# A change to a kernel

A Trainium2 kernel in raw Bass. Each change is traced through the code before it is run; then its result is given, and at the end why.

## The inputs

From the reference program:

~~~python
D_MODEL = 1024
BATCH = 1
SEQ = 1024
DEPTH = 2
HEAD_DIM = 64
N_MIXERS = 4
HEADS_PER_MIXER = D_MODEL // (N_MIXERS * HEAD_DIM)
GROUP_WIDTH = HEADS_PER_MIXER * HEAD_DIM
MIX_WIDTH = N_MIXERS * GROUP_WIDTH
BLOCK = 128
NORM_EPS = 1e-6
MLA_Q_RANK = 192
MLA_KV_RANK = 128
MLA_NOPE = 32
MLA_ROPE = 32
MLA_V = HEAD_DIM
ROPE_BASE = 10000.0
DILATED_PAIRS = ((128, 1), (512, 4), (2048, 16))
DIL_ALIGN = BLOCK * 16
SWA_WINDOW = 128
SWA_KV_HEADS = 2
SWA_GROUP = HEADS_PER_MIXER // SWA_KV_HEADS
N_GROUPS = 4
EXPERTS_PER_GROUP = 8
N_EXPERTS = N_GROUPS * EXPERTS_PER_GROUP
TOP_K = 2
D_EXPERT = 256
EXPERT_BLOCK = 128
IN_SPLITS = (MLA_Q_RANK, MLA_KV_RANK, MLA_ROPE, 3 * GROUP_WIDTH, 3 * GROUP_WIDTH, HEADS_PER_MIXER, GROUP_WIDTH, 2 * SWA_KV_HEADS * HEAD_DIM)
IN_WIDTH = sum(IN_SPLITS)
kernel_name = 'hybrid_headgroup_mla_dilated_fox_swa_hmoe'
_drawn_inputs = setup_inputs
def setup_inputs(seed: int = 0) -> dict:
    key = jax.random.key(seed)
    ks = jax.random.split(key, 20)
    def nrm(k, shape, scale):
        return jax.random.normal(k, shape, jnp.float32) * scale
    def gain(k, shape):
        return 1.0 + 0.02 * jax.random.normal(k, shape, jnp.float32)
    H = HEADS_PER_MIXER
    return {
        'x': nrm(ks[0], (BATCH, SEQ, D_MODEL), 1.0),
        'norm1_g': gain(ks[1], (DEPTH, D_MODEL)),
        'w_in': nrm(ks[2], (DEPTH, D_MODEL, IN_WIDTH), D_MODEL ** -0.5),
        'mla_gcq': gain(ks[3], (DEPTH, MLA_Q_RANK)),
        'mla_gckv': gain(ks[4], (DEPTH, MLA_KV_RANK)),
        'mla_wuq': nrm(ks[5], (DEPTH, MLA_Q_RANK, H * (MLA_NOPE + MLA_ROPE)), MLA_Q_RANK ** -0.5),
        'mla_wukv': nrm(ks[6], (DEPTH, MLA_KV_RANK, H * (MLA_NOPE + MLA_V)), MLA_KV_RANK ** -0.5),
        'qk_gq': gain(ks[7], (DEPTH, N_MIXERS, HEAD_DIM)),
        'qk_gk': gain(ks[8], (DEPTH, N_MIXERS, HEAD_DIM)),
        'fox_bf': 2.0 + 0.5 * jax.random.normal(ks[9], (DEPTH, H), jnp.float32),
        'sink': nrm(ks[10], (DEPTH, H), 0.5),
        'w_o': nrm(ks[11], (DEPTH, MIX_WIDTH, D_MODEL), 0.5 * MIX_WIDTH ** -0.5),
        'norm2_g': gain(ks[12], (DEPTH, D_MODEL)),
        'w_rg': nrm(ks[13], (DEPTH, D_MODEL, N_GROUPS), D_MODEL ** -0.5),
        'b_rg': nrm(ks[14], (DEPTH, N_GROUPS), 0.01),
        'w_re': nrm(ks[15], (DEPTH, D_MODEL, N_EXPERTS), D_MODEL ** -0.5),
        'b_re': nrm(ks[16], (DEPTH, N_EXPERTS), 0.01),
        'w1': nrm(ks[17], (DEPTH, N_EXPERTS, D_MODEL, D_EXPERT), D_MODEL ** -0.5),
        'w3': nrm(ks[18], (DEPTH, N_EXPERTS, D_MODEL, D_EXPERT), D_MODEL ** -0.5),
        'w2': nrm(ks[19], (DEPTH, N_EXPERTS, D_EXPERT, D_MODEL), D_EXPERT ** -0.5),
    }
def setup_inputs(seed=0):
    import zlib
    import numpy as np
    out = dict(_drawn_inputs(seed))
    spreads = {}
    factors = {'norm1_g': 2.763,
     'mla_gcq': 6.918,
     'mla_gckv': 5.742,
     'qk_gq': 3.596,
     'qk_gk': 4.575,
     'sink': 8.0}
    for name, (base, spread) in spreads.items():
        noise = np.random.default_rng([zlib.crc32(name.encode()), seed]).standard_normal(out[name].shape)
        drawn = base * np.exp(spread * noise) if base else spread * noise
        out[name] = jnp.asarray(drawn.astype(out[name].dtype))
    for name, factor in factors.items():
        out[name] = (out[name] * factor).astype(out[name].dtype)
    return out
~~~

## The kernel

This version passes the check below. Parts that the changes do not touch are left out, as marked.

~~~python
import itertools
from contextlib import ExitStack
import concourse.bass as bass
from concourse import mybir
ALU = mybir.AluOpType
ACT = mybir.ActivationFunctionType
AX = mybir.AxisListType
F32 = mybir.dt.float32
I32 = mybir.dt.int32
U32 = mybir.dt.uint32
P = 128
EPS = 1e-6
NEG = -1e30
HD = 64
HEADS = 4
MIXERS = 4
# ... lines 17 to 20 left out
CHUNKS = (352, 384, 384, 384, 388, 512)
# ... lines 22 to 26 left out
        self.sem, self.per_pass = sem, per_pass
    def at(self, done, k):
        return done * self.per_pass + k
def trunk(nc, ins, consts, scratch, out):
    x_in = ins["x"]
    _, SEQ, D = x_in.shape
    L = ins["w_o"].shape[0]
    NT = SEQ // P
    KT = D // P
    E = ins["w1"].shape[1]
    F = ins["w1"].shape[3]
    NG = ins["w_rg"].shape[2]
# ... lines 39 to 41 left out
    coff = [sum(CHUNKS[:c]) for c in range(len(CHUNKS))]
# ... lines 43 to 48 left out
    with ctx:
# ... lines 50 to 54 left out
        r_win = sb("r_win", [P, KT * W1D])
# ... lines 56 to 59 left out
        ident, ones, upto, before = (fixed[:, n * P:(n + 1) * P] for n in range(4))
        iota = fixed[:, 4 * P:5 * P]
        after = itertools.accumulate((5 * P, NT * NROPE, 1, 2 * NT, 1, 1))
        cos_sin, pick, targets, key_col, expert_col = (fixed[:, a:b] for a, b in itertools.pairwise(after))
        cos_sin = cos_sin.rearrange("p (a t c) -> p a t c", a=2, t=NT)
        extra = sb("extra", [P, 4096])
# ... lines 66 to 88 left out
        s.KT = KT
        s.NT = NT
# ... lines 91 to 93 left out
        s.coff = coff
        s.counted = counted
        s.r_win = r_win
# ... lines 97 to 123 left out
        s.D = D
# ... lines 125 to 134 left out
        s.before = before
# ... lines 136 to 164 left out
        s.extra = extra
# ... lines 166 to 169 left out
        attend_sems = attend_signals(s)
# ... lines 171 to 177 left out
        s.attend_sems = attend_sems
# ... lines 179 to 181 left out
        for layer in range(L):
# ... lines 183 to 194 left out
def keep_busy(pe, s, bank, count, cols=512):
    for _ in range(count):
        pe.matmul(bank[:, 0:cols], s.ident, s.filler[:, 0:cols], start=True, stop=True)
def bcast(ap, shape):
    return ap.to_broadcast(shape)
# ... lines 200 to 207 left out
def load_w_in(sp, s, g, layer, chunks=range(len(CHUNKS))):
# ... lines 209 to 213 left out
    sig = s.counted
    NT = s.NT
# ... lines 216 to 228 left out
    g.mm = sig("projected", 6 * NT)
# ... lines 230 to 242 left out
    g.sc = sig("heads_scaled", 4 * NT)
# ... lines 244 to 247 left out
    half = s.NT // 2
# ... lines 249 to 257 left out
    for n, (a, b, place) in enumerate(y_places(s, t)):
        sp.dma_start(place, s.y_dram[(n // 2 * s.NT + t) * P:(n // 2 * s.NT + t + 1) * P, a:b]).then_inc(
            g.x[t % 2].sem, 16)
def project(nc, s, g, layer, block):
    P_, NT, KT = P, s.NT, s.KT
    D = s.D
    x_t = [s.r_tile[:, j * 1024:(j + 1) * 1024] for j in range(2)]
# ... lines 265 to 276 left out
    bk = s.banks
# ... lines 278 to 283 left out
    def blockfn(block):
# ... lines 285 to 452 left out
        def _(dve):
# ... lines 454 to 462 left out
            def evac_x(i, j):
# ... lines 464 to 472 left out
                for half in range(2):
                    to = uT[j][:, 4 * half:4 * half + 4, :]
# ... lines 475 to 480 left out
            def sum_squares(after, out, squares):
                dve.wait_ge(g.sq.sem, after)
                nc.vector.tensor_reduce(out, squares.rearrange("p (h c) -> p h c", c=HD), AX.X,
                                        ALU.add).then_inc(g.red.sem, 1)
# ... lines 485 to 543 left out
        def _(pool):
# ... lines 545 to 550 left out
            def scale(t, m):
                n = 8 if m < 3 else 6
                heads = pm[m][:, t, 0:HD * n].rearrange("p (h c) -> p h c", c=HD)
                nc.gpsimd.tensor_tensor(heads, heads, bcast(s.rs[:, t, 8 * m:8 * m + n].unsqueeze(2), [P, n, HD]),
                                        ALU.mult).then_inc(g.sc.sem, 1)
            def rotate(t):
# ... lines 557 to 561 left out
                x1, x2 = hv[:, :, 32:48], hv[:, :, 48:64]
# ... lines 563 to 568 left out
                nc.gpsimd.tensor_tensor(x1, rot[:, 0], rot[:, 1], ALU.subtract).then_inc(g.rope.sem, 1)
                nc.gpsimd.tensor_tensor(x2, rot[:, 2], rot[:, 3], ALU.add).then_inc(g.rope.sem, 1)
            for t in range(NT):
                last = t == NT - 1
# ... lines 573 to 593 left out
PAIRS = MIXERS * HEADS // 2
# ... lines 595 to 605 left out
        self.bank, self.at = bank, at
class Step:
    def __init__(self, i, pair, k, blocks, last):
        self.i, self.pair, self.k, self.last = i, pair, k, last
# ... lines 610 to 612 left out
        self.items, at = [], 0
# ... lines 614 to 618 left out
        self.both = any(x.nk > 512 for x in self.items)
# ... lines 620 to 658 left out
    sig = s.counted
    NT = s.NT
# ... lines 661 to 671 left out
    g.wo = sig("w_o_loaded", 16)
# ... lines 673 to 688 left out
    g.nm = sig("heads_normalised", 2 * PAIRS)
    return g
def attend(nc, s, g, layer, block):
    NT, SEQ = s.NT, s.SEQ
    HALF = NT // 2
    bk, pm = s.banks, s.pm
# ... lines 695 to 701 left out
    weights = cut(6144, 2048, 3)
# ... lines 703 to 715 left out
    s.w_o = s.r_proj[:, 0:8192].rearrange("p (k n) -> p k n", k=8)
# ... lines 717 to 738 left out
        sem = g.ra if who == "a" else g.rv
# ... lines 740 to 745 left out
    def spread_denominators(sp, pair, half):
# ... lines 747 to 751 left out
        if n >= 2:
            sp.wait_ge(g.nm.sem, g.nm.at(layer, n - 1))
# ... lines 754 to 756 left out
    def normalise(pool, pair, half):
        n = 2 * pair + half
        mine = mixT[:, 2 * MIXER_OF[pair // 2] + pair % 2, HALF * half:HALF * (half + 1), :]
        pool.wait_ge(g.on.sem, g.on.at(layer, n + 1))
        pool.wait_ge(g.dr[n % 2].sem, g.dr[n % 2].at(layer, 32 * (n // 2 + 1)))
        nc.gpsimd.tensor_tensor(mine, mine, spread_to(n).rearrange("p (t n) -> p t n", n=P),
                                ALU.mult).then_inc(g.nm.sem, 1)
    s.spread_denominators, s.normalise = spread_denominators, normalise
    @block.sync
    def _(sp):
# ... lines 767 to 774 left out
        for st in steps:
# ... lines 776 to 781 left out
            if st.k == 0 and st.pair == 4:
                sp.wait_ge(g.pv.sem, g.pv.at(layer, last_of(3)))
                sp.dma_start(s.w_o, s.ins["w_o"][layer].rearrange("(k p) n -> p k n", p=P)).then_inc(g.wo.sem, 16)
# ... lines 785 to 796 left out
    def _(pe):
# ... lines 798 to 802 left out
        def transpose_heads(pair, q):
            a, half = q // 2, q % 2
            m, x = MIXER_OF[pair // 2], pair % 2
            pe.wait_ge(gp.sc.sem, gp.sc.at(layer, 4 * (NT - 1) + (4, 1, 2, 3)[m]))
            bank = take("qk", (pair, q))
# ... lines 808 to 817 left out
        def sum_fox():
            bank = take("fox", 0)
# ... lines 820 to 829 left out
        def turn_cum():
            bank = take("cum", 0)
            pe.wait_ge(g.rv.sem, g.rv.at(layer, emptied(ring_at["fox", 0], "v")))
            pe.transpose(bank[0:NT * HEADS, 0:P], cum.rearrange("p t h -> p (t h)"), s.ident[:, :]).then_inc(g.tp.sem, 1)
        def turn_denominators(pair, half):
            bank = take("norm", (pair, half))
            pe.wait_ge(g.rd.sem, g.rd.at(layer, 2 * pair + half + 1))
            pe.transpose(bank[0:2 * HALF, 0:P], rden[:, 2 * (pair % 2) + half, :], s.ident[:, :]).then_inc(g.tp.sem, 1)
        def logits(st):
# ... lines 839 to 845 left out
            for n, qb in enumerate(st.qbs):
                two = st.items[2 * n:2 * n + 2]
                at, nk = two[0].kb0 * P, two[0].nk
                for c in range(0, nk, 512):
                    cw = min(512, nk - c)
                    for it in two:
                        rows = slice(HD * it.j, HD * (it.j + 1))
# ... lines 853 to 856 left out
        def transpose_weights(st, n):
# ... lines 858 to 860 left out
            bank = take("w", (st.i, n))
# ... lines 862 to 908 left out
    def _(pool):
        def within_blocks(pair, j):
            h = 2 * (pair % 2) + j
            pool.wait_ge(g.cu[h].sem, g.cu[h].at(layer, 16))
            nc.gpsimd.tensor_tensor(cum_diag[pair % 2][j].rearrange("p (t n) -> p t n", n=P),
                                    cum_keys[pair % 2][j].rearrange("p (t n) -> p t n", n=P),
                                    bcast(causal[:, SEQ - P:SEQ].unsqueeze(1), [P, NT, P]),
                                    ALU.add).then_inc(g.cd.sem, 1)
# ... lines 917 to 925 left out
    def _(act):
# ... lines 927 to 951 left out
        def weights_out(st, n):
# ... lines 953 to 956 left out
            nc.scalar.activation(pT[st.i % 2][:, at * P:(at + count) * P],
                                 ring_bank("w", (st.i, n))[:, 0:count * P], ACT.Copy).then_inc(g.ra.sem, 1)
        def heads_done(pair, half):
            act.wait_ge(g.pv.sem, g.pv.at(layer, step_of(pair, HALF * (half + 1) - 1).i + 1))
            if pair == 0:
                act.wait_ge(gp.sc.sem, gp.sc.at(layer, 4 * NT if half == 1 else 4 * (NT - 1) + 1))
# ... lines 963 to 966 left out
            nc.scalar.activation(mixT[:, 2 * MIXER_OF[pair // 2] + pair % 2, HALF * half:HALF * (half + 1), :],
                                 O.rearrange("p (t n) -> p t n", n=P), ACT.Copy).then_inc(g.on.sem, 1)
# ... lines 969 to 974 left out
            nc.scalar.activation(turned_den[n % 2], ring_bank("norm", (pair, half))[0:2 * HALF, 0:P],
                                 ACT.Copy).then_inc(g.ra.sem, 1)
# ... lines 977 to 999 left out
    def _(dve):
# ... lines 1001 to 1007 left out
        def forget_and_max(st):
            x = st.pair % 2
            lower = [it for it in st.items if it.qb > 0]
            for it in lower:
                at, nk = 512 * it.bank, it.nk - P
                nc.vector.tensor_tensor_reduce(
                    out=weights[st.slot][:, it.at * P:it.at * P + nk],
                    in0=s.bank_pairs[it.j][:, at:at + nk], in1=cum_keys[x][it.j][:, 0:nk], scale=1.0, scalar=3e38,
                    op0=ALU.add, op1=ALU.min, accum_out=floor[:, x, it.j, it.qb:it.qb + 1]).then_inc(g.lw.sem, 1)
# ... lines 1017 to 1019 left out
            for it in st.items:
                at, nk = 512 * it.bank, it.nk - P
                nc.vector.tensor_tensor_reduce(
# ... lines 1023 to 1025 left out
                    op0=ALU.add, op1=ALU.min, accum_out=negmax[:, x, it.j, it.qb:it.qb + 1]).then_inc(g.mx.sem, 1)
        def bias_and_max(st):
# ... lines 1028 to 1037 left out
            if st.i >= 3:
                last = ring_at["w", (st.i - 3, len(steps[st.i - 3].groups) - 1)]
                dve.wait_ge(g.tp.sem, g.tp.at(layer, last + 1))
# ... lines 1041 to 1062 left out
        def invert(pair, half):
# ... lines 1064 to 1066 left out
            if m == 3:
                dve.wait_ge(g.sk.sem, g.sk.at(layer, 2 * x + half + 1))
                nc.vector.tensor_tensor(den[:, x, :, b], den[:, x, :, b], sinkexp[:, x, :, b],
                                        ALU.add).then_inc(g.sa.sem, 1)
# ... lines 1071 to 1076 left out
        def last_heads(step):
            if step == 0:
                dve.wait_ge(gp.mo.sem, gp.mo.at(layer, 7 * NT + 3))
                nc.vector.tensor_tensor(s.fox[:, 0], s.fg[:, :, :],
                                        bcast(s.fox_b[:, :].unsqueeze(1), [P, NT, HEADS]),
                                        ALU.add).then_inc(g.fxd.sem, 1)
                s.last_sums()
            elif step == ROOTS_AT + 1:
# ... lines 1085 to 1087 left out
                nc.vector.tensor_tensor(s.fox[:, 1], s.fox[:, 1], s.fox[:, 2], ALU.subtract).then_inc(g.fxd.sem, 1)
# ... lines 1089 to 1122 left out
def first(i):
# ... lines 1124 to 1126 left out
QUARTER, LONG = 32, 96
FIRST_KEY = 2.0 ** 18
SETS = 7
ORDER = "TTTTTPTTPTPP"
AFTER_W_O, SPLIT, FIRST_ORDER = 3, 2, (0, 1, 4, 2, 3, 5, 6)
# ... lines 1132 to 1134 left out
def plan_units(experts_n):
    units = [Unit(f, [f], [[(0, P)]]) for f in range(ALONE)]
    quarters = [(q, q + QUARTER) for q in range(0, P, QUARTER)]
# ... lines 1138 to 1153 left out
    place = {r: (c, 0) for c, r in enumerate(needed[:SETS])}
    first_loads, todo = [(c, r) for c, r in enumerate(needed[:SETS])], needed[SETS:]
    for n, u in enumerate(units):
        u.sets, u.loads = [place[r] for r in u.ranks], []
        for r in u.ranks:
            if left_by[r] == n and todo:
                c, use = place[r]
                place[todo[0]] = (c, use + 1)
                u.loads.append((c, todo.pop(0)))
    assert not todo
    assert all(c not in (1, SPLIT, 6) for u in units[-2:] for c, _ in u.sets)
    assert all(c != 6 for u in units[-3:] for c, _ in u.sets)
    return units, [first_loads[c] for c in FIRST_ORDER]
def route_signals(s):
    sig = s.counted
    NT, E = s.NT, s.E
    g = Shared()
# ... lines 1171 to 1177 stand in the diff
    g.r = sig("h_scale_ready", NT)
    g.hT = sig("h_transposed", NT)
# ... lines 1180 to 1203 left out
    U = len(units)
# ... lines 1205 to 1216 left out
    g.to = sig("tokensT_ready", 2 * U)
# ... lines 1218 to 1228 left out
    g.t1 = sig("next_pass_slots_copied", 1)
# ... lines 1230 to 1234 left out
def weight_sets(s, last_layer):
    n13, n2 = s.KT * 2 * s.F, s.F // P * s.D
    n = n13 + n2
    at = s.KT * s.coff[-1] + s.KT * CHUNKS[-1] - 2 * n
    assert at >= n and at + n <= s.KT * s.coff[-1]
    def whole(region):
        return region[:, 0:n13], region[:, n13:n]
    low, middle, top = (whole(s.r_win[:, a:a + n]) for a in (at - n, at, at + n))
    tiles = whole(s.r_tile[:, s.NT * s.D - n:s.NT * s.D])
    split = s.extra[:, 0:n13], s.r_tile[:, 0:n2]
    assert n2 <= s.NT * s.D - n
    after_w_o, beside = whole(s.r_proj[:, 0:n]), whole(s.r_proj[:, 15104:15104 + n])
    return [middle, low, split, after_w_o, beside, *((top, tiles) if last_layer else (tiles, top))]
# ... lines 1248 to 1253 stand in the diff
    w = s.r_proj
    units, first_loads = plan_units(E)
    U = len(units)
# ... lines 1257 to 1259 left out
    x_t = pair_of(8192, D)
    hT = [a.rearrange("p (k n) -> p k n", k=KT) for a in pair_of(10240, D)]
    squares = w[:, 21248:21248 + D]
    at = [12288]
# ... lines 1264 to 1267 left out
    w_r = take(KT * R).rearrange("p (k n) -> p k n", k=KT)
# ... lines 1269 to 1272 left out
    both, upto_now = [take(E) for _ in range(2)], [take(E) for _ in range(2)]
# ... lines 1274 to 1277 left out
    dg, eg, sums = [take(NG) for _ in range(2)], [take(NG) for _ in range(2)], [take(4) for _ in range(2)]
    kept = s.rs[:, :, :].rearrange("p t n -> p (t n)")
    slot_rows, slot_gates = kept[:, 0:2 * E].bitcast(I32), kept[:, 2 * E:4 * E]
    next_code, next_place = (s.extra[:, 2 * NT * P * a:2 * NT * P * (a + 1)].rearrange(
# ... lines 1282 to 1288 left out
    both_parts = take(R)
    cnti = take(1, I32)
# ... lines 1291 to 1296 stand in the diff
    xg = pair_of(8192, D)
    xT = hT
    sil, hid = pair_of(21248, F), pair_of(21248 + 2 * F, F)
    hidT = [w[:, a:a + F].rearrange("p (k n) -> p k n", n=P) for a in (21248 + 4 * F, 14848)]
    yg = [[s.r_win[:, (2 * t + k) * D:(2 * t + k + 1) * D] for k in range(2)] for t in range(NT)]
    def rows(dram, t):
# ... lines 1303 to 1312 left out
    def load_x(eng, t):
        src = s.x_f if layer == 0 else s.out_f
        if layer > 0:
            xs = s.project_sems.xs[t % 2]
            eng.wait_ge(xs.sem, xs.at(layer - 1, 16 * (t // 2 + 1)))
        eng.dma_start(x_t[t % 2], rows(src, t)).then_inc(g.x[t % 2].sem, 16)
    with nc.Block() as block:
        @block.sync
        def _(sp):
            load_x(sp, 0)
            load_x(sp, 1)
            sp.dma_start(w_r[:, :, 0:NG], ins["w_rg"][layer].rearrange("(p k) n -> p k n", k=KT)).then_inc(
                g.wr.sem, 16)
            sp.dma_start(w_r[:, :, NG:R], ins["w_re"][layer].rearrange("(p k) n -> p k n", k=KT)).then_inc(
# ... lines 1327 to 1330 left out
            with passes(sp):
# ... lines 1332 to 1334 left out
                def load_w13(c, e):
                    for n, name in enumerate(("w1", "w3")):
                        sp.dma_start(w13[c][:, n], ins[name][layer, e].rearrange("(p k) n -> p k n", k=KT)).then_inc(
# ... lines 1338 to 1342 left out
                    for w_in in [s.project_sems.w_in[c] for c in AHEAD_CHUNKS]:
                        wait_alone(sp, s, w_in.sem, w_in.at(done, 16))
# ... lines 1345 to 1350 stand in the diff
                sp.wait_ge(g.id.sem, g.id.at(layer, 1))
                sp.wait_ge(g.hs.sem, g.hs.at(layer, 16 * NT))
                ranked = [(c, expert(r)) for c, r in first_loads[AT_ONCE:]]
                for n, (c, e) in enumerate(ranked):
# ... lines 1355 to 1358 left out
                    if n == 0:
                        load_w2(SPLIT, SPLIT)
                left = []
                for n in range(U):
# ... lines 1363 to 1372 left out
                    if n == U - 3 and not last_layer:
                        sp.wait_ge(g.ym.sem, g.ym.at(done, n))
                        load_w_in(sp, s, s.project_sems, layer + 1, range(len(CHUNKS) - 1, len(CHUNKS)))
                    if n == U - 2:
                        sp.wait_ge(g.ym.sem, g.ym.at(done, n))
                        for t in tiles_at_sets(s, last_layer):
                            sp.dma_start(h_t[t], rows(s.h_dram, t)).then_inc(g.hb.sem, 16)
# ... lines 1380 to 1387 left out
            if last_layer:
                for t in range(NT):
                    for k in range(2):
                        sp.dma_start(yg[t][k], rows(s.y_dram, k * NT + t)).then_inc(g.yg[t].sem, 16)
                for t in range(NT):
                    sp.wait_ge(g.ad.sem, 2 * (t + 1))
                    sp.dma_start(rows(s.out_f, t), h_t[t]).then_inc(g.st.sem, 16)
# ... lines 1395 to 1402 stand in the diff
            wait_alone(pool, s, g.hs.sem, g.hs.at(layer, 16 * NT))
            wait_alone(pool, s, g.xz.sem, 2 * (layer + 1))
# ... lines 1405 to 1430 left out
                next_round(pool)
        @block.tensor
# ... lines 1433 to 1448 stand in the diff
                    pe.wait_ge(g.xo.sem, g.xo.at(layer, 2 * t))
                    pe.wait_ge(g.lc.sem, g.lc.at(layer, t))
                xs = h_t[t].rearrange("p (q k) -> p k q", k=KT)
                for k in range(KT):
                    mm = pe.transpose(bk[4 + k // 4][:, (k % 4) * P:(k % 4 + 1) * P], xs[:, k, :], s.ident[:, :])
                mm.then_inc(g.hT.sem, 1)
            def router_logits(t):
                pe.wait_ge(g.xo.sem, g.xo.at(layer, 2 * t + 2))
                if t == 0:
                    pe.wait_ge(g.wr.sem, g.wr.at(layer, 32))
                for k in range(KT):
                    part = HD * (k % 2)
                    mm = pe.matmul(bk[5][part:part + R, 0:P], w_r[:, k, :], hT[t % 2][:, k, :], start=(k < 2),
                                   stop=(k >= KT - 2))
                mm.then_inc(g.lt.sem, 1)
            def turn_logits(t):
                pe.wait_ge(g.lc.sem, g.lc.at(layer, t + 1))
                pe.matmul(bk[6][:, 0:R], turned[t % 2][0:HD + R, :], both_parts[0:HD + R, :], start=True,
                          stop=True).then_inc(g.lm.sem, 1)
            def count_pairs(t):
                j = t % 2
                pe.wait_ge(g.ch.sem, g.ch.at(layer, CHOICE_STEPS * (t + 1) - 1))
                if t > 0:
                    pe.wait_ge(g.pl.sem, g.pl.at(layer, PLACE_STEPS * t))
                pe.matmul(bk[6][:, 64:64 + E], s.before[:, :], both[j], start=True, stop=False)
                pe.matmul(bk[6][:, 64:64 + E], s.ones[:, :], upto_now[1 - j], start=False, stop=True).then_inc(
                    g.ps.sem, 1)
            def sum_slots(t):
                j, last = t % 2, t == NT - 1
                pe.wait_ge(g.pl.sem, g.pl.at(layer, PLACE_STEPS * (t + 1)))
                if not last:
                    pe.wait_ge(g.gv.sem, g.gv.at(layer, GATE_STEPS * (t + 1)))
                for k in range(2):
                    mm = pe.matmul(bk[7][:, 0:P], code[j][:, k, :], place1[j][:, k, :],
                                   start=False, stop=(last and k == 1))
                mm.then_inc(g.tb.sem, 1)
# ... lines 1485 to 1491 left out
            def rank_slots(bank, c, rows, block):
                to, of = bank[:, E * c:E * c + U], rank_of[rows, E * block:E * block + E]
# ... lines 1494 to 1496 left out
                for n in range(2):
                    pe.matmul(beside[:, n, :], slots_t[rows, QUARTER * n:QUARTER * (n + 1)], of[:, FULL:shared],
                              start=True, stop=True)
                halves = of[:, shared:E].rearrange("p (a h) -> p h a", h=2)
                for h in range(2):
                    mm = pe.matmul(to[HD * h:HD * (h + 1), FULL:U], slots_t[rows, 0:HD], halves[:, h, :],
# ... lines 1503 to 1508 left out
                return rank_slots(bk[6], 1, slice(2 * E, P), 1)
            pe.matmul(bk[7][:, 0:P], s.ident[:, :], bcast(s.junk[:, 0:1], [P, P]), start=True, stop=False)
# ... lines 1511 to 1542 stand in the diff
            for a in range(0, P, E):
                mm = pe.matmul(bk[2][a:a + E, E:E + 2], totals, s.ones[:, 0:2], start=True, stop=True)
            mm.then_inc(g.ct.sem, 1)
            keep_busy(pe, s, bk[1], 1, 256)
            sum_slots(NT - 1)
            keep_busy(pe, s, bk[1], 1)
# ... lines 1549 to 1554 left out
            pe.matmul(bk[4][:, 2 * E:3 * E], bcast(limit[0:2 * E, :], [2 * E, P]), s.ident[0:2 * E, 0:E],
# ... lines 1556 to 1560 left out
            with passes(pe):
# ... lines 1562 to 1571 left out
                def hidden(n):
# ... lines 1573 to 1575 left out
                    pe.wait_ge(g.to.sem, g.to.at(done, 2 * n + 2))
# ... lines 1577 to 1619 left out
                pe.wait_ge(g.t1.sem, g.t1.at(done, 1))
# ... lines 1621 to 1624 left out
            if not last_layer:
                keep_busy(pe, s, bk[5], 2)
        @block.scalar
        def _(act):
            if not last_layer:
                load_tables(act, s, s.project_sems, layer + 1)
# ... lines 1631 to 1638 stand in the diff
                nc.scalar.activation(s.rx[:, t % 2, 1:2], s.rx[:, t % 2, 0:1], ACT.Sqrt,
                                     bias=s.eps[:, 0:1]).then_inc(g.rt.sem, 1)
            def gate_exps(t):
                j = t % 2
                act.wait_ge(g.gd.sem, g.gd.at(layer, 2 * t + 2))
                nc.scalar.activation(eg[j], dg[j], ACT.Exp, accum_out=sums[j][:, 0:1]).then_inc(g.ge.sem, 1)
                nc.scalar.activation(sums[j][:, 1:2], sums[j][:, 3:4], ACT.Exp).then_inc(g.ge.sem, 1)
            def copy_turned(t):
                act.wait_ge(g.lt.sem, g.lt.at(layer, t + 1))
# ... lines 1648 to 1655 stand in the diff
                done = count(act)
                def first_half(n):
# ... lines 1658 to 1661 left out
                    nc.scalar.activation(y_t[j][:, 0:512], bk[6][:, :], ACT.Copy,
                                         scale=slot_gates[:, col:col + 1]).then_inc(g.ya.sem, 1)
                act.wait_ge(g.sg.sem, g.sg.at(done, 1) + layer)
                for n in range(U):
# ... lines 1666 to 1672 left out
                    nc.scalar.activation(hidT[j], bk[4][:, 0:F].rearrange("p (k n) -> p k n", n=P),
                                         ACT.Copy).then_inc(g.ho.sem, 1)
# ... lines 1675 to 1682 left out
        @block.vector
        def _(dve):
# ... lines 1685 to 1693 stand in the diff
                    normal = s.attend_sems.nm
                    dve.wait_ge(normal.sem, normal.at(layer, 2 * PAIRS))
                for half in range(2):
                    v.tensor_tensor(
                        hT[t % 2][:, 4 * half:4 * half + 4, :], bk[4 + half].rearrange("p (k n) -> p k n", k=4),
                        bcast(s.gain2[:, 4 * half:4 * half + 4].unsqueeze(2), [P, 4, P]),
                        ALU.mult).then_inc(g.xo.sem, 1)
                dve.wait_ge(g.rt.sem, g.rt.at(layer, t + 1))
                v.reciprocal(rr[:, t, :], bcast(s.rx[:, t % 2, 1:2], [P, 2])).then_inc(g.r.sem, 1)
            def choose(t):
                j = t % 2
                n = [0]
                def step(ins):
                    n[0] += 1
                    ins.then_inc(g.ch.sem, 1)
                def link(ins):
                    step(ins)
                    dve.wait_ge(g.ch.sem, g.ch.at(layer, CHOICE_STEPS * t + n[0]))
                dve.wait_ge(g.r.sem, g.r.at(layer, t + 1))
                dve.wait_ge(g.lm.sem, g.lm.at(layer, t + 1))
                step(v.scalar_tensor_tensor(out=gl[:, t, 0:NG], in0=bk[6][:, 0:NG], scalar=rr[:, t, 0:1],
                                            in1=s.route_b[:, 0:NG], op0=ALU.mult, op1=ALU.add))
                link(v.scalar_tensor_tensor(out=lg[j], in0=bk[6][:, NG:R], scalar=rr[:, t, 0:1],
                                            in1=s.route_b[:, NG:R], op0=ALU.mult, op1=ALU.add))
                link(v.max(gm[:, t, :], gl[:, t, :]))
                link(v.max_index(gi[j], gm[:, t, :], gl[:, t, :]))
                link(v.tensor_copy(gif[j], gi[j][:, 0:1]))
                link(v.tensor_scalar(other[j], s.iota[:, 0:NG], gif[j], -1.0, ALU.is_equal, ALU.add))
                link(v.scalar_tensor_tensor(out=masked[j].rearrange("p (g e) -> p g e", g=NG),
                                            in0=bcast(other[j].unsqueeze(2), [P, NG, s.PER]), scalar=BIG,
                                            in1=lg[j].rearrange("p (g e) -> p g e", g=NG),
                                            op0=ALU.mult, op1=ALU.add))
                link(v.max(em[:, t, :], masked[j]))
                link(v.max_index(ei[j], em[:, t, :], masked[j]))
                link(v.tensor_copy(eif[:, t, :], ei[j][:, 0:2]))
                step(v.tensor_scalar(masks[j][:, 0, :], s.iota[:, 0:E], eif[:, t, 0:1], None, ALU.is_equal))
                link(v.tensor_scalar(masks[j][:, 1, :], s.iota[:, 0:E], eif[:, t, 1:2], None, ALU.is_equal))
                link(v.tensor_tensor(both[j], masks[j][:, 0, :], masks[j][:, 1, :], ALU.add))
                step(v.tensor_tensor(upto_now[j], upto_now[1 - j], both[j], ALU.add))
                assert n[0] == CHOICE_STEPS, n[0]
                step2 = v.tensor_tensor(dg[j], gl[:, t, 0:NG], bcast(gm[:, t, 0:1], [P, NG]), ALU.subtract)
                step2.then_inc(g.gd.sem, 1)
                v.tensor_tensor(sums[j][:, 3:4], em[:, t, 1:2], em[:, t, 0:1], ALU.subtract).then_inc(g.gd.sem, 1)
            def place(t):
                j = t % 2
                n = [0]
                def step(ins):
                    n[0] += 1
                    ins.then_inc(g.pl.sem, 1)
                def link(ins):
                    step(ins)
                    dve.wait_ge(g.pl.sem, g.pl.at(layer, PLACE_STEPS * t + n[0]))
                if t >= 2:
                    dve.wait_ge(g.tb.sem, g.tb.at(layer, t - 1))
                for k in range(2):
                    step(v.tensor_scalar(code[j][:, k, 0:E], masks[j][:, k, :], s.targets[:, 2 * t + k:2 * t + k + 1],
                                         None, ALU.mult))
                if t == NT - 1:
                    v.memset(code[j][:, :, 2 * E:P], 0.0)
                dve.wait_ge(g.ps.sem, g.ps.at(layer, t + 1))
                link(v.tensor_tensor(prod[j], masks[j], bcast(bk[6][:, 64:64 + E].unsqueeze(1), [P, 2, E]), ALU.mult))
                link(v.tensor_reduce(rel[:, t, :], prod[j], AX.X, ALU.add))
                step(v.tensor_scalar(place1[j][:, 0, :], s.iota, rel[:, t, 0:1], None, ALU.is_equal))
                step(v.tensor_scalar(place1[j][:, 1, :], s.iota, rel[:, t, 1:2], None, ALU.is_equal))
                assert n[0] == PLACE_STEPS, n[0]
            def weigh(t):
                j = t % 2
                n = [0]
                def step(ins):
                    n[0] += 1
                    ins.then_inc(g.gv.sem, 1)
                def link(ins):
                    step(ins)
                    dve.wait_ge(g.gv.sem, g.gv.at(layer, GATE_STEPS * t + n[0]))
                dve.wait_ge(g.ge.sem, g.ge.at(layer, 2 * t + 2))
                link(v.scalar_tensor_tensor(out=sums[j][:, 2:3], in0=sums[j][:, 1:2], scalar=1.0,
                                            in1=sums[j][:, 0:1], op0=ALU.add, op1=ALU.mult))
                link(v.reciprocal(gates[:, t, 0:1], sums[j][:, 2:3]))
                link(v.tensor_tensor(gates[:, t, 1:2], gates[:, t, 0:1], sums[j][:, 1:2], ALU.mult))
                for k in range(2):
                    step(v.tensor_scalar(code[j][:, k, 2 * E:3 * E], masks[j][:, k, :], gates[:, t, k:k + 1], None,
                                         ALU.mult))
                step(v.tensor_scalar(code[j][:, :, 3 * E:4 * E], masks[j], rr[:, t, 0:1], None, ALU.mult))
                assert n[0] == GATE_STEPS, n[0]
# ... lines 1778 to 1801 left out
            def rows_out(n):
# ... lines 1803 to 1806 left out
                v.scalar_tensor_tensor(out=slot_rows[:, 0:U], in0=row_less, scalar=SKIP, in1=bk[0][:, 0:U],
                                       op0=ALU.add, op1=ALU.add).then_inc(g.ix.sem, 1)
# ... lines 1809 to 1816 left out
            v.tensor_tensor(both_parts, s.ident[:, 0:R], s.ident[:, HD:HD + R], ALU.add).then_inc(g.bp.sem, 1)
            v.tensor_scalar(above, s.iota[:, 0:E], -FIRST_KEY, AT_ONCE * FIRST_KEY, ALU.mult, ALU.add).then_inc(
                g.kr.sem, 1)
            dve.wait_ge(g.kr.sem, g.kr.at(layer, 1))
            v.scalar_tensor_tensor(out=key_row, in0=above, scalar=0.0, in1=s.iota[:, 0:E], op0=ALU.max,
# ... lines 1822 to 1834 stand in the diff
            dve.wait_ge(g.p0.sem, g.p0.at(layer, 1))
            rows_out(g.row.at(count(dve), 1) + layer)
# ... lines 1837 to 1844 left out
            v.tensor_scalar(cnti[0:1, :], cnt[0:1, 1:2], 1.3333, float(P - 1), ALU.mult, ALU.add).then_inc(g.nr.sem, 1)
            dve.wait_ge(g.nr.sem, g.nr.at(layer, 3))
            v.tensor_scalar(s.nrounds[0:1, 0:1], cnti[0:1, :], 7, None, ALU.logical_shift_right).then_inc(g.nr.sem, 1)
            weigh(NT - 1)
            dve.wait_ge(g.tg.sem, g.tg.at(layer, 1))
            dve.wait_ge(g.t0.sem, g.t0.at(layer, 1))
            v.tensor_tensor(slots_t[2 * E:P, :], bk[3][2 * E:P, 0:P], slots_t[2 * E:P, :], ALU.add).then_inc(
# ... lines 1852 to 1855 left out
            with passes(dve):
                done = count(dve)
                def evac_tokens(n):
                    j = n % 2
                    dve.wait_ge(g.xt.sem, g.xt.at(done, n + 1))
                    for half in range(2):
                        v.tensor_tensor(
                            xT[j][:, 4 * half:4 * half + 4, :], bk[half].rearrange("p (k n) -> p k n", k=4),
                            bcast(s.gain2[:, 4 * half:4 * half + 4].unsqueeze(2), [P, 4, P]),
                            ALU.mult).then_inc(g.to.sem, 1)
# ... lines 1866 to 1884 left out
                def next_codes(part):
                    n = 2 * NT
                    def wide(a, cols):
# ... lines 1888 to 1891 left out
                    if part == 0:
                        v.tensor_tensor(here, along(E), wide(flat[1], E), ALU.is_equal).then_inc(g.nv.sem, 1)
                        v.memset(next_code[:, :, E:2 * E], 0.0).then_inc(g.nv.sem, 1)
                        v.tensor_tensor(next_place, along(P), wide(flat[0], P), ALU.is_equal).then_inc(g.nv.sem, 1)
                    else:
# ... lines 1897 to 1901 left out
                        v.tensor_tensor(here, here, wide(s.targets, E), ALU.mult).then_inc(g.nv.sem, 1)
# ... lines 1903 to 1919 left out
                v.tensor_copy(slots_t[:, :], bk[5][:, 0:P]).then_inc(g.t1.sem, 1)
# ... lines 1921 to 1927 left out
            if last_layer:
                for t in range(NT):
                    dve.wait_ge(g.yg[t].sem, 32)
                    for k in range(2):
                        v.tensor_tensor(h_t[t], h_t[t], yg[t][k], ALU.add).then_inc(g.ad.sem, 1)
# ... lines 1933 to 1991 left out
def kernel(**inputs):
# ... lines 1993 to 2006 left out
    scratch = {
        "h": nc.dram_tensor("residual", (seq, d), F32, kind="Internal").ap(),
        "den": nc.dram_tensor("denominators", (depth, 2 * PAIRS, 2, seq // P // 2, P), F32, kind="Internal").ap(),
        "cum": nc.dram_tensor("gate_sums", (depth, seq // P, HEADS, P), F32, kind="Internal").ap(),
# ... lines 2011 to 2015 left out
~~~

## The check

Each version is built for the chip and then run in the instruction-level simulator with its race detector on. The run must end, and the outputs must be finite and agree with the reference within bounds. A version can fail by a data race, a semaphore race, a deadlock, NaN or inf, wrong values, a read of memory that it has not written, or a refusal by the build. The simulator fills memory that was never written with NaN and refuses most reads of bytes that still belong to an earlier tile.

## Change 1, to the kernel above

~~~diff
--- before.py
+++ after.py
@@ -1171,7 +1171,12 @@
     g.wr = sig("router_weights_loaded", 32)
     g.x = [sig(f"residual_loaded{j}", 16 * NT // 2) for j in range(2)]
     g.hs = sig("h_stored", 16 * NT)
-    g.wo = sig("output_projected", NT)
+    g.wo = sig("output_projected", NT - 2 * SQUARES)
+    g.tc = sig("weights_combined", 4)
+    g.sc = sig("rows_combined", 4 * SQUARES)
+    g.pp = sig("pair_products", 7 * SQUARES)
+    g.fc = sig("first_products_copied", SQUARES)
+    g.su = sig("pair_sums", SUMS * SQUARES)
     g.h = sig("h_ready", NT)
     g.sq = sig("h_squares_summed", NT)
     g.rt = sig("h_root_taken", NT)
@@ -1248,6 +1253,7 @@
 def tiles_at_sets(s, last_layer):
     return range(s.NT if last_layer else s.F // P)
 CHOICE_STEPS, PLACE_STEPS, GATE_STEPS, RANK_STEPS = 14, 6, 6, 8
+SQUARES, SUMS = 3, 9
 def route_experts(nc, s, g, layer):
     NT, KT, D, R, NG, E, F = s.NT, s.KT, s.D, s.R, s.NG, s.E, s.F
     bk, pairs, ins = s.banks, s.bank_pairs, s.ins
@@ -1291,6 +1297,16 @@
     eif, rel, gates, rr = s.eif, s.rel, s.gates, s.rr
     h_t = [s.r_tile[:, t * D:(t + 1) * D] for t in range(NT)]
     mix = [a.rearrange("p (k n) -> p k n", k=KT) for a in h_t]
+    half, wide = KT // 2, D // 2
+    b11, b12, b21, b22 = (s.w_o[:, half * a:half * (a + 1), wide * b:wide * (b + 1)] for a in range(2) for b in range(2))
+    at_top = s.KT * s.coff[-1] + s.KT * CHUNKS[-1] - 3 * half * wide
+    combined = [s.r_win[:, at_top + half * wide * n:at_top + half * wide * (n + 1)] for n in range(3)]
+    combined.append(s.extra[:, 0:half * wide])
+    t1, t2, t3, n4 = (a.rearrange("p (k n) -> p k n", k=half) for a in combined)
+    s1, s2, s3, s4 = (s.extra[:, half * (wide + P * n):half * (wide + P * (n + 1))] for n in range(4))
+    u2 = s.r_win[:, 0:wide]
+    def quarters(p):
+        return [h_t[2 * p + a][:, wide * b:wide * (b + 1)] for a in range(2) for b in range(2)]
     w13 = [a.rearrange("p (c k n) -> p c k n", c=2, k=KT) for a, _ in weight_sets(s, last_layer)]
     w2 = [a.rearrange("p (k n) -> p k n", k=F // P) for _, a in weight_sets(s, last_layer)]
     y_t = pair_of(6144, D)
@@ -1345,6 +1361,8 @@
                 for c, e in first_loads[:AT_ONCE]:
                     if c == AFTER_W_O:
                         sp.wait_ge(g.h.sem, g.h.at(layer, NT))
+                    if c == SPLIT:
+                        sp.wait_ge(g.pp.sem, g.pp.at(layer, 7 * SQUARES))
                     load_w13(c, e)
                     if c != SPLIT:
                         load_w2(c, e)
@@ -1395,8 +1413,26 @@
                 sp.wait_ge(g.st.sem, 16 * NT)
         @block.gpsimd
         def _(pool):
-            for half in range(2):
-                s.normalise(pool, PAIRS - 1, half)
+            def combine(p, first, last):
+                a11, a12, a21, a22 = quarters(p)
+                sums = ((s3, a11, a21, ALU.subtract, 3), (s1, a21, a22, ALU.add, 6), (s2, s1, a11, ALU.subtract, 4),
+                        (s4, a12, s2, ALU.subtract, 7))
+                for n in range(first, last):
+                    to, a, b, op, read_by = sums[n]
+                    if p > 0:
+                        pool.wait_ge(g.pp.sem, g.pp.at(layer, 7 * (p - 1) + read_by))
+                    if n > 0:
+                        pool.wait_ge(s.attend_sems.nm.sem, s.attend_sems.nm.at(
+                            layer, 2 * PAIRS - 1 + 2 * p // (NT // 2)))
+                    if n > 1:
+                        pool.wait_ge(g.sc.sem, g.sc.at(layer, 4 * p + n))
+                    nc.gpsimd.tensor_tensor(to, a, b, op).then_inc(g.sc.sem, 1)
+            combine(0, 0, 1)
+            s.normalise(pool, PAIRS - 1, 0)
+            combine(0, 1, 4)
+            s.normalise(pool, PAIRS - 1, 1)
+            for p in range(1, SQUARES):
+                combine(p, 0, 4)
             pool.wait_ge(g.h.sem, g.h.at(layer, NT))
             for j in range(2):
                 nc.gpsimd.memset(xg[j], 0.0).then_inc(g.xz.sem, 1)
@@ -1433,16 +1469,41 @@
         def _(pe):
             def project_part(t, part):
                 c, k0 = part // 4, 2 * (part % 4)
-                if part == 0 and t >= 2:
+                if t == 2 * SQUARES and part == 0:
+                    pe.wait_ge(g.su.sem, g.su.at(layer, SUMS * SQUARES))
+                if t == 2 * SQUARES + 1 and part == 4:
                     pe.wait_ge(g.h.sem, g.h.at(layer, t - 1))
-                if part == 3 and t % (NT // 2) == 0:
-                    normal = s.attend_sems.nm
-                    pe.wait_ge(normal.sem, normal.at(layer, 2 * PAIRS - 1 + t // (NT // 2)))
                 for k in range(k0, k0 + 2):
                     mm = pe.matmul(bk[2 * (t % 2) + c][:, :], mix[t][:, k, :], s.w_o[:, k, 512 * c:512 * c + 512],
                                    start=(k == 0), stop=(k == KT - 1))
                 if part == 7:
                     mm.then_inc(g.wo.sem, 1)
+            def pair_part(p, part):
+                n, k0 = part // 2, 2 * (part % 2)
+                a11, a12, a21, a22 = quarters(p)
+                rows, weights, bank = ((a11, b11, 0), (a12, b21, 1), (s3, t3, 2), (s2, t2, 3), (a22, n4, 1), (s1, t1, 2),
+                                       (s4, b22, 3))[n]
+                if n == 1 and k0 == 2:
+                    normal = s.attend_sems.nm
+                    pe.wait_ge(normal.sem, normal.at(layer, 2 * PAIRS - 1 + 2 * p // (NT // 2)))
+                if k0 == 0:
+                    read_by = (SUMS * (p - 1) + 4, SUMS * (p - 1) + 7, SUMS * p, 0, SUMS * p + 2, SUMS * p + 3,
+                               SUMS * p + 4)[n]
+                    if n == 3 and p > 0:
+                        pe.wait_ge(g.h.sem, g.h.at(layer, 2 * p))
+                    elif read_by > 0:
+                        pe.wait_ge(g.su.sem, g.su.at(layer, read_by))
+                    combined_rows, combined_weights = {2: 1, 3: 3, 5: 2, 6: 4}, {2: 2, 3: 3, 4: 4, 5: 1}
+                    if n in combined_rows:
+                        pe.wait_ge(g.sc.sem, g.sc.at(layer, 4 * p + combined_rows[n]))
+                    if n in combined_weights:
+                        pe.wait_ge(g.tc.sem, g.tc.at(layer, combined_weights[n]))
+                rows = rows.rearrange("p (k n) -> p k n", k=half)
+                for k in range(k0, k0 + 2):
+                    mm = pe.matmul(bk[bank][:, :], rows[:, k, :], weights[:, k, :], start=(k == 0),
+                                   stop=(k == half - 1))
+                if k0 == 2:
+                    mm.then_inc(g.pp.sem, 1)
             def transpose_h(t):
                 pe.wait_ge(g.h.sem, g.h.at(layer, t + 1))
                 if t > 0:
@@ -1511,32 +1572,66 @@
             pe.wait_ge(g.bp.sem, g.bp.at(layer, 1))
             s_wo = s.attend_sems.wo
             pe.wait_ge(s_wo.sem, s_wo.at(layer, 16))
-            for part in range(8):
-                project_part(0, part)
-            for t in range(NT):
+            for part in range(14):
+                pair_part(0, part)
+            for p in range(1, SQUARES):
                 def more(*parts):
                     for part in parts:
-                        if t + 1 < NT:
-                            project_part(t + 1, part)
-                last = t == NT - 1
-                more(0)
-                if last:
-                    keep_busy(pe, s, bk[1], 1)
-                transpose_h(t)
-                if last:
-                    keep_busy(pe, s, bk[1], 1)
-                more(1, 2)
-                router_logits(t)
-                more(3)
-                turn_logits(t)
-                more(4)
-                if t > 0:
-                    sum_slots(t - 1)
-                more(5)
-                if last:
-                    keep_busy(pe, s, bk[1], 2)
-                count_pairs(t)
-                more(6, 7)
+                        pair_part(p, part)
+                for n, t in enumerate((2 * p - 2, 2 * p - 1)):
+                    at = 7 * n
+                    more(at)
+                    transpose_h(t)
+                    more(at + 1, at + 2)
+                    router_logits(t)
+                    more(at + 3)
+                    turn_logits(t)
+                    more(at + 4)
+                    if t > 0:
+                        sum_slots(t - 1)
+                    more(at + 5)
+                    count_pairs(t)
+                    more(at + 6)
+            t = 2 * SQUARES
+            project_part(t, 0)
+            transpose_h(t - 2)
+            project_part(t, 1)
+            project_part(t, 2)
+            router_logits(t - 2)
+            project_part(t, 3)
+            turn_logits(t - 2)
+            project_part(t, 4)
+            sum_slots(t - 3)
+            project_part(t, 5)
+            count_pairs(t - 2)
+            transpose_h(t - 1)
+            project_part(t, 6)
+            project_part(t, 7)
+            router_logits(t - 1)
+            project_part(t + 1, 0)
+            turn_logits(t - 1)
+            project_part(t + 1, 1)
+            sum_slots(t - 2)
+            project_part(t + 1, 2)
+            count_pairs(t - 1)
+            transpose_h(t)
+            project_part(t + 1, 3)
+            project_part(t + 1, 4)
+            router_logits(t)
+            project_part(t + 1, 5)
+            turn_logits(t)
+            project_part(t + 1, 6)
+            sum_slots(t - 1)
+            project_part(t + 1, 7)
+            count_pairs(t)
+            keep_busy(pe, s, bk[1], 1)
+            transpose_h(t + 1)
+            keep_busy(pe, s, bk[1], 1)
+            router_logits(t + 1)
+            turn_logits(t + 1)
+            sum_slots(t)
+            keep_busy(pe, s, bk[1], 2)
+            count_pairs(t + 1)
             pe.wait_ge(g.ch.sem, g.ch.at(layer, CHOICE_STEPS * NT))
             totals = upto_now[(NT - 1) % 2]
             pe.matmul(bk[2][:, 0:E], s.ones[:, :], totals, start=True, stop=True)
@@ -1631,8 +1726,9 @@
             def scale(t):
                 act.wait_ge(g.h.sem, g.h.at(layer, t + 1))
                 act.dma_start(rows(s.h_dram, t), h_t[t]).then_inc(g.hs.sem, 16)
-                if t + 2 < NT:
+                if t < 2 * SQUARES and t % 2 == 0:
                     load_x(act, t + 2)
+                    load_x(act, t + 3)
                 nc.scalar.activation(squares, h_t[t], ACT.Square, scale=D ** -0.5,
                                      accum_out=s.rx[:, t % 2, 0:1]).then_inc(g.sq.sem, 1)
                 act.wait_ge(g.sq.sem, g.sq.at(layer, t + 1))
@@ -1648,8 +1744,16 @@
                 if t >= 2:
                     act.wait_ge(g.lm.sem, g.lm.at(layer, t - 1))
                 nc.scalar.activation(turned[t % 2][0:HD + R, :], bk[5][0:HD + R, 0:P], ACT.Copy).then_inc(g.lc.sem, 1)
+            def copy_product(p):
+                act.wait_ge(g.pp.sem, g.pp.at(layer, 7 * p + 1))
+                if p > 0:
+                    act.wait_ge(g.su.sem, g.su.at(layer, SUMS * (p - 1) + 6))
+                nc.scalar.activation(u2, bk[0][:, :], ACT.Copy).then_inc(g.fc.sem, 1)
+            copy_product(0)
             for t in range(NT):
                 scale(t)
+                if t % 2 == 0 and 0 < t // 2 + 1 < SQUARES:
+                    copy_product(t // 2 + 1)
                 copy_turned(t)
                 gate_exps(t)
             with passes(act):
@@ -1685,9 +1789,35 @@
             v = nc.vector
             def h_tile(t):
                 j = t % 2
-                dve.wait_ge(g.wo.sem, g.wo.at(layer, t + 1))
+                dve.wait_ge(g.wo.sem, g.wo.at(layer, t - 2 * SQUARES + 1))
                 dve.wait_ge(g.x[j].sem, g.x[j].at(layer, 16 * (t // 2 + 1)))
                 v.tensor_tensor(h_t[t], pairs[j][:, :], x_t[j], ALU.add).then_inc(g.h.sem, 1)
+            def pair_sum(p, n):
+                h11, h12, h21, h22 = quarters(p)
+                x11, x12, x21, x22 = (x_t[a][:, wide * b:wide * (b + 1)] for a in range(2) for b in range(2))
+                x2 = x_t[1].rearrange("p (c n) -> p c n", c=2)
+                def twice(a):
+                    return bcast(a.unsqueeze(1), [P, 2, wide])
+                to, a, b, product, earlier = (
+                    (x11, x11, bk[0], 1, 0), (h11, x11, bk[1], 2, 1), (x2, x2, twice(bk[2]), 3, 0),
+                    (u2, u2, bk[3], 4, 0), (x12, x12, u2, 4, 4), (x2, x2, twice(u2), 4, 4),
+                    (h21, x21, bk[1], 5, 6), (h22, x22, bk[2], 6, 6), (x12, x12, bk[2], 6, 5),
+                    (h12, x12, bk[3], 7, 9))[n - 1]
+                dve.wait_ge(g.pp.sem, g.pp.at(layer, 7 * p + product))
+                if n in (1, 3):
+                    j = n // 2
+                    dve.wait_ge(g.x[j].sem, g.x[j].at(layer, 16 * (p + 1)))
+                if n == 4:
+                    dve.wait_ge(g.fc.sem, g.fc.at(layer, p + 1))
+                if n == 2:
+                    dve.wait_ge(g.sc.sem, g.sc.at(layer, 4 * p + 3))
+                if earlier:
+                    dve.wait_ge(g.su.sem, g.su.at(layer, SUMS * p + earlier))
+                done = v.tensor_tensor(to, a, b, ALU.add)
+                if n <= SUMS:
+                    done.then_inc(g.su.sem, 1)
+                else:
+                    done.then_inc(g.h.sem, 2)
             def evac_hT(t):
                 dve.wait_ge(g.hT.sem, g.hT.at(layer, t + 1))
                 if t == 1:
@@ -1822,13 +1952,50 @@
                                    op1=ALU.subtract)
             for j in range(2):
                 v.memset(code[j][:, :, E:2 * E], 0.0)
-            for t in range(NT):
-                h_tile(t)
+            dve.wait_ge(s.attend_sems.wo.sem, s.attend_sems.wo.at(layer, 16))
+            for n, (to, a, b) in enumerate(((t1, b12, b11), (t3, b22, b12), (t2, b22, t1), (n4, b21, t2))):
+                if n >= 2:
+                    dve.wait_ge(g.tc.sem, g.tc.at(layer, 2 * n - 3))
+                v.tensor_tensor(to, a, b, ALU.subtract).then_inc(g.tc.sem, 1)
+            for n in range(1, SUMS + 2):
+                pair_sum(0, n)
+            for p in range(1, SQUARES):
+                t = 2 * p - 2
                 evac_hT(t)
+                pair_sum(p, 1)
                 choose(t)
+                pair_sum(p, 2)
+                pair_sum(p, 3)
                 place(t)
-                if t + 1 < NT:
-                    weigh(t)
+                weigh(t)
+                for n in (4, 5, 6):
+                    pair_sum(p, n)
+                evac_hT(t + 1)
+                pair_sum(p, 7)
+                choose(t + 1)
+                pair_sum(p, 8)
+                pair_sum(p, 9)
+                place(t + 1)
+                weigh(t + 1)
+                pair_sum(p, 10)
+            t = 2 * SQUARES
+            evac_hT(t - 2)
+            choose(t - 2)
+            place(t - 2)
+            weigh(t - 2)
+            evac_hT(t - 1)
+            h_tile(t)
+            choose(t - 1)
+            place(t - 1)
+            weigh(t - 1)
+            evac_hT(t)
+            choose(t)
+            h_tile(t + 1)
+            place(t)
+            evac_hT(t + 1)
+            weigh(t)
+            choose(t + 1)
+            place(t + 1)
             rank_experts()
             dve.wait_ge(g.tb.sem, g.tb.at(layer, NT))
             v.tensor_copy(slots_t[:, :], bk[7][:, 0:P]).then_inc(g.t0.sem, 1)
~~~

### Trace

1. Hunks in order.
 - `route_signals`: `g.wo` per pass becomes NT-6=2; new `tc` 4, `sc` 12, `pp` 21, `fc` 3, `su` 27.
 - `SQUARES, SUMS = 3, 9`.
 - Views: `b11..b22` of `s.w_o`; t1,t2,t3 at the top of `r_win`; n4 in `extra[0:2048]`; s1..s4 in `extra[2048:4096]`; `u2` = `r_win[:,0:512]`; `quarters` of `h_t`.
 - sync: the SPLIT load waits pp 21.
 - gpsimd: `combine` interleaved with `normalise`.
 - tensor: `pair_part` and a new schedule.
 - scalar: x loads in pairs, `copy_product`.
 - vector: `pair_sum`, weight combinations, a new order.

2. Algebra. Rows A: a11 = tile 2p columns 0:512 (k 0..3), a12 = k 4..7, a21/a22 for tile 2p+1. `mix` shares the bytes of `h_t`, so `mix[t][:,k,:]` is stationary and the product is tile rows by output columns.
 Weights: t1=b12-b11, t3=b22-b12, t2=b22-t1, n4=b21-t2. Rows: s3=a11-a21, s1=a21+a22, s2=s1-a11, s4=a12-s2. Products: P1=a11b11, P2=a12b21, P3=s3t3, P4=s2t2, P5=a22n4, P6=s1t1, P7=s4b22.
 Winograd: U2=P1+P4, U3=U2+P3, c11=P1+P2, c12=U2+P6+P7, c21=U3-a22(t2-b21)=U3+P5, c22=U3+P6. Sums: n=3 adds P3 to x21 and x22; n=5 adds u2 to x12; n=6 adds u2 to x21,x22; n=7 P5 to h21; n=8 P6 to h22; n=9 P6 to x12; n=10 P7. All match.

3. Shapes. `extra` is 4096 wide: n4 0:2048; s_n starts at 4*(512+128n)=2048+512n, four of 512, ending at 4096. `at_top` = 8*1892+8*512-6144 = 19232-6144=13088. r_win has KT*W1D columns; W1D is on a left-out line, but `weight_sets` asserts a top within KT*coff[-1], and 8*2404=19232 is presumably the region's end, since chunk 5 lies there.
 `x2` is [128,2,512]; bank broadcast with zero step on one PSUM input: the second input is SBUF. For n=6 both are SBUF. For n=1, in0 is x and in1 PSUM. One PSUM input at most. Pool operands are all SBUF: `h_t`, `extra`. Legal.

4. Does the combined weights region collide with set loads in flight? AT_ONCE loads first_loads = FIRST_ORDER (0,1,4,2,3,5,6). `at` = 19232-2n, n=8*512+2*1024=6144, so at=6944. middle 6944..13088, low 800..6944, top 13088..19232. Combined t1..t3 = 13088..19232: exactly top. `u2` 0..512 lies below low at 800. split = extra[0:4096] and r_tile[0:2048].
 Set 0 middle and 1 low start early, disjoint from both. Set 4 beside = r_proj 15104..21248. Squares is at 21248. Set 2 (split) waits pp 21: all products done, hence n4 and s1..s4 finished being read by PE; Pool's s reads of s (s4 reads s2) precede P7 through sc. DVE's n4 is read by PE only. Set 3 r_proj 0:6144 waits g.h NT. Set 5/6 (top or tiles) lie in `first_loads[AT_ONCE:]` or after, behind `id` and hs 16*NT, after all tiles. If AT_ONCE is 4 or 5, the order middle, low, beside, split, after_w_o holds.
 Does a split wait delay after_w_o into a cycle? SP is only waiting on PE, which needs x tiles loaded: x 0,1 on SP earlier, the rest on act. No cycle. `w_in` AHEAD_CHUNKS loads come later than this by their waits.

5. Free at pass start? Extra and r_win top hold what from attention? `top` in the first layer takes no attention use printed; attend's `cut(6144,...)` base is unseen. `u2` at r_win 0..512: attend and route are separate Blocks or at least separate `nc.Block()`; the route opens `with nc.Block() as block`, while attend takes `block`. Pool normalises the last pair inside route, whose spread region and mixT are live: `spread_to(n)`. Does spread_to lie in extra or r_win? The lines are left out. If it lay in extra, s3 would be overwritten; not decidable. Low set load in r_win 800.. and middle start early in the old code, so the spread region would hardly lie there.

6. The early Pool op `combine(0,0,1)`: s3=a11-a21 reads heads k 0..3 of tiles 0,1 before the last normalise. mixT index for a pair is `2*MIXER_OF+x`. Old code gated at `part == 3`, which touches k 6,7 (k0=2*3). So only k 6 or 7 belongs to the last pair, and k 0..5 are ready by then. Pair PAIRS-2 shares the mixer, so k 6 for it: its normalise was earlier in attend. But is the earlier normalise on Pool ordered for Pool? s3 reads k 0..3 written by normalises of other mixers; across cores each partition is its own core, and same partition. Does an earlier wait on nm cover it? Old PE read k 0..5 in part 0 to 2 with no wait, so a barrier (Block end) or a prior wait orders it.
 k of a21/a22 sums: n=1 s1 reads a22 (k 7), waits nm 2*8-1+0=15: with PAIRS=8, 15 means the half 0 normalise is done. p=1: 2//4=0 →15. p=2: 4//4=1 →16. Tiles 4,5 are half 1. Right. PE n=1 k0=2 (k 6,7 of a12) has the same wait; P5's a22 follows.
 Pool order: normalise half 1 comes after combine(0,1,4); combine(0) n=2 waits sc 2, own; fine. p=1 n=0 waits pp 3 (P3 p=0), fine.

7. Same-engine chains: n=2 waits sc 4p+2 (s3,s1 done), n=3 waits 4p+3. s2 needs a11: no pending. s1 overwritten at p waits pp 7(p-1)+6, P6 read; s2 waits +4, P4; s4 waits +7; s3 +3. Also s2's overwrite vs s4's Pool read: sc order 4p+... : s4 of p-1 completed as P7 needs it, and n=2 at p follows n=1's wait +6, which in PE order does not give s4. PE waits sc 4(p-1)+4 before P7, which is 7th; pp+6 does not imply it. But sc 4p+2 does: sc counts all four of p-1. Closed.

8. PE counts. combined_rows {2:1,3:3,5:2,6:4}: s3 is sc 1, s1 2, s2 3, s4 4. Match. combined_weights {2:2,3:3,4:4,5:1}: DVE order t1,t3,t2,n4; match. DVE waits: n=2 (t2 reads t1) waits tc 1, n=3 waits tc 3. Match.
 Banks: P1 0, P2 1, P3 2, P4 3, P5 1, P6 2, P7 3. read_by: P5 waits su 9p+2 (n=2 read bank1); P6 waits +3; P7 waits +4 (n=4 read bank3). p>0: P1 bank0 waits 9(p-1)+4: n=1 read, and n=4 follows `fc`, so act's copy is done. P2 bank1 waits 9(p-1)+7, P5 read. P3 bank2 waits 9p = n 9 done. P4 bank3 waits h 2p = n 10 done. Match.
 Bank 0 read by act and DVE n=1 together: act copy waits pp 7p+1, DVE n=1 waits pp 7p+1. Both read bank 0, the same quadrants, and nothing orders them. Question: does anything hold one? Act for p=0: `copy_product(0)` waits only pp 1. DVE `pair_sum(0,1)`: waits pp 1 and x[0] 16; no fc.

9. The PSUM page states ScalarE-read with VectorE-read on one bank × quadrant raises `PSUM_COLLISION`, in every run with overlapping streams. Does the simulator's detector count it? The check option names "a PSUM bank conflict among them". Timing at p=0: DVE reaches pair_sum(0,1) after the four weight sums, each about 2 µs; P1 needs only w_o, so act's copy may run long before. For p=1, copy_product(1) follows scale(0) on act, with pp 8; DVE pair_sum(1,1) follows evac_hT(0). Neither read waits on the other: DVE's evac_hT(0) waits `hT` and `rt` 1, whose Sqrt precedes act's copy, and act's copy waits su 6. No fc wait until n=4. The accesses are unordered on both sides.

10. Is bank-level read-read what a data-race detector reports? Two reads of the same bytes are not an ordinary race; it depends on whether the detector treats bank conflicts for reads. Other places in the passing code: weights copied by act and DVE from the same ring bank? `forget_and_max` is DVE only. Not decided by printed lines.

11. DVE sums. n=2 writes h11 = a11 region: readers P1 (pp≥2), s3 (sc 1), s2 (sc 3) — waits sc 4p+3. h21 (n=7) overwrites a21: s3, s1 done. h22 (n=8) over a22: P5 read (product 6), s1. h12 (n=10) over a12: P2, s4; product 7 implies s4. Good.
 n=5 waits su 4; n=9 waits 5; n=10 waits 9. n=4 u2 overwrites act's copy: fc. Act copy for p waits su 9(p-1)+6: n=5,6 read u2. n=8 and 7 wait 6; n=6 waits 4 and needs n=3: su is in order. x tiles: act loads x(t+2),x(t+3) at even t after g.h t+1; h increments by 2 at n=10, so both x tiles are free. t=0,2,4 load 2..7. Good.
 n=10 also clears squares 0..: `g.h.at 2p+2`; total 6+2=8=NT.

12. Tail: project_part(6) uses banks 0,1 after su 27; t=7 part 0 bank 2 needs su 27 (PE earlier), part 4 bank 3 waits h 6 (n=10 read). h_tile(6) pairs[0] after wo 1. DVE x[0] 16*4. Router banks 4..6 are per tile. Order check: PE transpose_h(6) waits h 7 and lc 6; DVE h_tile(6) precedes choose(5), which needs turn_logits(5), earlier on PE. PE project 6 parts 6,7 precede wo; DVE's place(4) needs count_pairs(4), earlier than part 6. sum_slots(5) after turn_logits(6): weigh(5) done before evac_hT(6); fine. PE count_pairs(6) needs choose(6), before h_tile(7); fine. evac_hT(7) needs transpose_h(7), which needs h 8. No cycle. Steady loop: transpose(0) follows pair_part(1,0); evac_hT(0) then pair_sum(1,1). PE more(0) and more(1,2) hold pair_part(1,0..2): no wait beyond su of p=0. count_pairs(t) at=5 (P3) waits choose(t); P4 (part 6) needs h 2p, present. For n=1, part 8 is P5 waiting su 9p+2, before router_logits(2p-1); DVE emits su 9p+2 before place. Part 10 (P6) waits 9p+3, ahead of weigh. Part 12 (P7) waits 9p+4, before evac_hT(t+1), fine; transposition of t+1 precedes. Fine.

13. Weighing: counts, algebra and queue orders close. The one unordered pair is act and DVE both reading bank 0 after P1, on all quadrants. On the schedule, p=0 has act far ahead of DVE. For p=1,2 act does a store issue, two loads, a Square and a Sqrt before `copy_product`, while DVE runs evac_hT then pair_sum; overlap is possible. If the detector orders only conflicting writes, the version passes; if it counts bank reads, it fails as B. Riskiest access otherwise is the early s3 in extra, resting on attention's end. The forecast leans to a bank conflict only moderately.

Verdict before the run: it passes the check (chance of passing: 57 in 100).

### Result

The version failed with a data race.

~~~text
PsumBankConflict: PSUM bank conflict (core 0): DVE READ(banks0) and the earlier Activation READ(banks0) both use PSUM bank 0, partitions 0-31, and nothing orders them: the earlier instruction is Activation instruction #381 and engine DVE is only synchronized with Activation instructions through #379.
Prior Instruction I-7591 : ACT Activation wait:S[pair_products]>=1 out=[dt.float32@r_win_set:[[19232, 128], [1, 512]]] in=[dt.float32@banks0_set:[[1024, 128], [1, 512]], 0, 1, 0] func=ActivationFunctionType.Copy  update:S[first_products_copied]++1
Current Instruction I-7956 : DVE TensorTensor wait:S[residual_loaded0]>=16 out=[dt.float32@r_proj_set+8192:[[22528, 128], [1, 512]]] in=[dt.float32@r_proj_set+8192:[[22528, 128], [1, 512]], dt.float32@banks0_set:[[1024, 128], [1, 512]]] op=AluOpType.add  update:S[pair_sums]++1
~~~

## Trying a fix

Step 8 found this fault: Activation #381 is `copy_product(0)` and the DVE read is `pair_sum(0, 1)`, both on bank 0 after `pair_products` 1. DVE, synchronised only through Activation #379, needs the `fc` wait at n = 1, before its bank read, not at n = 4.

~~~diff
--- before.py
+++ after.py
@@ -1808,5 +1808,5 @@
                     j = n // 2
                     dve.wait_ge(g.x[j].sem, g.x[j].at(layer, 16 * (p + 1)))
-                if n == 4:
+                if n == 1:
                     dve.wait_ge(g.fc.sem, g.fc.at(layer, p + 1))
                 if n == 2:
~~~

Each first sum now reads bank 0 only after the matching `copy_product`, and the same wait still covers `u2` at n = 4. For p > 0 that copy needs `scale(2p - 2)` and sums already issued on DVE, so no cycle appears; no count changes. PE's later write is ordered through `su`. The remaining risk is a second fault later in the new schedule or in left-out regions that this early stop hid. Chance of passing: 80 in 100.

The patched version passed the check.

The run confirms that ordering DVE's first sum behind the ACT copy clears the reported conflict and that no second fault appears in this check; the patched version was not run on a chip. The patch cures the fault. Sum 1 must not run beside the copy, since both read bank 0; sums 2 and 3, which read banks 1 and 2, now wait for the copy too. The order could instead be the other way round: ACT waits in `copy_product` for su 9p+1 and the `fc` wait goes back to n = 4. With the `fc` wait left at n = 1 the two engines would wait for each other. No run tested that order.

## Why change 1 failed

The rule that decides the case is on the Trainium skill's PSUM page: two different engines on one bank × quadrant must be ordered, reads against reads included. That page reports error 1004 and mostly wrong data for overlapping reads, so results on a chip can be wrong whenever the two overlap. Before the change, the projection's sums came out through DVE's `h_tile`, and no printed ACT line of `route_experts` read banks 0 to 3.

The trace in hindsight. Step 9 cited the page that makes read-read a collision. Step 10 then fell back on "Two reads of the same bytes are not an ordinary race" and "Not decided by printed lines", and the verdict was a pass. The printed check does not contain the words about a PSUM bank conflict that step 9 quotes, but the result files one under data race, and the PSUM page includes reads against reads. With no wait between the two engines, a failure followed from steps 8 and 9.

Step 9's timing discussion was beside the point, since the check asks for an order between the two reads and not for an overlap. Step 11's "n=10 also clears squares 0.." is badly put, though the total after it is right: sum 10 writes h12 and increments `g.h` by 2, giving 6 over three squares, plus 2 from `h_tile`, which is 8. Step 6's "each partition is its own core" is false: a Pool core serves 16 partitions. Step 13's forecast that "leans to a bank conflict" does not agree with the verdict of a pass. Step 3's presumed r_win width of 19232 is confirmed by the message's row step.

To carry over. When a change lets two engines use one PSUM bank in the same quadrant, look for a chain of waits that orders the two accesses, whichever columns they touch. Read against read counts, and a shared wait on the matmul does not order two readers.
